# A change to a kernel

A Trainium2 kernel in raw Bass for eight cores. Each change is traced through the code before it is run; then its result is given, and at the end why.

## The inputs

From the reference program:

~~~python
D_MODEL = 1024
BATCH = 4
SEQ = 4096
DEPTH = 2
D_MIX = D_MODEL
N_MIXERS = 4
D_GROUP = D_MIX // N_MIXERS
HEADS_PER_MIXER = 4
HEAD_DIM = D_GROUP // HEADS_PER_MIXER
CHUNK = 128
CONF_KERNEL = 31
POOL_WINDOWS = (2, 4, 8, 16)
SHORT_KERNEL = 3
N_EXPERTS = 16
N_EXPERT_GROUPS = 4
EXPERTS_PER_GROUP = N_EXPERTS // N_EXPERT_GROUPS
TOP_K = 2
D_EXPERT = 512
D_IN_GMLP = 2 * D_GROUP
D_IN_CONF = 2 * D_GROUP
D_IN_POOL = D_GROUP
D_IN_SCONV = 3 * D_GROUP
D_IN = D_IN_GMLP + D_IN_CONF + D_IN_POOL + D_IN_SCONV
ALPHA = (2 * DEPTH) ** 0.25
BETA = (8 * DEPTH) ** -0.25
LN_EPS = 1e-5
RMS_EPS = 1e-6
kernel_name = "hybrid_gmlp_conformer_pool_shortconv_sharedrouter_moe"
def setup_inputs(seed: int = 0) -> dict:
    key = jax.random.key(seed)
    ks = jax.random.split(key, 24)
    L = DEPTH
    def nrm(k, shape, scale):
        return jax.random.normal(k, shape, jnp.float32) * scale
    return {
        "x": nrm(ks[0], (BATCH, SEQ, D_MODEL), 1.0),
        "w_in": nrm(ks[1], (L, D_MODEL, D_IN), D_MODEL ** -0.5),
        "gm_ln_g": 1.0 + nrm(ks[2], (L, D_GROUP), 0.02),
        "gm_ln_b": nrm(ks[3], (L, D_GROUP), 0.02),
        "gm_w_s": nrm(ks[4], (L, HEADS_PER_MIXER, CHUNK, CHUNK), CHUNK ** -0.5),
        "gm_b_s": 1.0 + nrm(ks[5], (L, HEADS_PER_MIXER, CHUNK), 0.02),
        "cf_dw_w": nrm(ks[6], (L, CONF_KERNEL, D_GROUP), CONF_KERNEL ** -0.5),
        "cf_dw_b": nrm(ks[7], (L, D_GROUP), 0.02),
        "cf_ln_g": 1.0 + nrm(ks[8], (L, D_GROUP), 0.02),
        "cf_ln_b": nrm(ks[9], (L, D_GROUP), 0.02),
        "cf_pw": nrm(ks[10], (L, D_GROUP, D_GROUP), D_GROUP ** -0.5),
        "pool_w": nrm(ks[11], (L, len(POOL_WINDOWS), HEAD_DIM, HEAD_DIM), HEAD_DIM ** -0.5),
        "pool_scale": 1.0 + nrm(ks[12], (L, D_GROUP), 0.02),
        "sc_w": nrm(ks[13], (L, SHORT_KERNEL, D_GROUP), SHORT_KERNEL ** -0.5),
        "mix_norm_g": 1.0 + nrm(ks[14], (L, D_MIX), 0.02),
        "w_o": nrm(ks[15], (L, D_MIX, D_MODEL), BETA * D_MIX ** -0.5),
        "ln1_g": 1.0 + nrm(ks[16], (L, D_MODEL), 0.02),
        "ln1_b": nrm(ks[17], (L, D_MODEL), 0.02),
        "router_w": nrm(ks[18], (D_MODEL, N_EXPERTS), D_MODEL ** -0.5),
        "router_b": nrm(ks[19], (N_EXPERTS,), 0.01),
        "exp_w_gate": nrm(ks[20], (L, N_EXPERTS, D_MODEL, D_EXPERT), D_MODEL ** -0.5),
        "exp_w_up": nrm(ks[21], (L, N_EXPERTS, D_MODEL, D_EXPERT), D_MODEL ** -0.5),
        "exp_w_down": nrm(ks[22], (L, N_EXPERTS, D_EXPERT, D_MODEL), BETA * D_EXPERT ** -0.5),
        "ln2_g": 1.0 + nrm(ks[23], (L, D_MODEL), 0.02),
        "ln2_b": nrm(jax.random.fold_in(ks[23], 1), (L, D_MODEL), 0.02),
    }
~~~

## The kernel

This version passes the check below. Parts that the changes do not touch are left out, as marked.

~~~python
from contextlib import ExitStack
import numpy as np
import concourse.bass as bass
import concourse.mybir as mybir
from concourse.bass_utils import run_bass_kernel_spmd
F32 = mybir.dt.float32
BF16 = mybir.dt.bfloat16
I32 = mybir.dt.int32
ALU = mybir.AluOpType
AF = mybir.ActivationFunctionType
AX = mybir.AxisListType
_DSZ = {F32: 4, BF16: 2, I32: 4}
L = 2
D = 1024
NCORES = 8
SEQ = 4096
TM = 2048
HALO = 128
T = TM + HALO
NT = T // 128
NE = 16
# ... lines 22 to 26 left out
MBLOCKS = [(0, 384), (384, NB), (896, NB), (1408, NB), (1920, 256)]
CAP = 352
GW = 1056
PRE = [e for e in range(NE) if e % 2 == 0 or e == 1]
CT = 3
ROWS = [128, 128, 96]
assert sum(ROWS) == CAP
NSLOT = NE * CAP
# ... lines 35 to 51 left out
    def v(self, fn):
        return Ref(fn(self.ap), self.buf, self.box)
# ... lines 54 to 62 left out
        self.whole = False
# ... lines 64 to 72 left out
class View:
    def __init__(self, buf, f0, dtype, F):
        self.b = buf
        self.off = f0 * buf.esz
        self.esz = _DSZ[dtype]
        self.F = F
        self.ap = buf.h[:, f0:f0 + F * self.esz // buf.esz].bitcast(dtype)
    def __call__(self, f0=0, f1=None, p0=0, p1=128):
        if f1 is None:
            f1 = self.F
        assert 0 <= f0 < f1 <= self.F
        if self.b.whole:
            return Ref(self.ap[p0:p1, f0:f1], self.b, (0, self.b.P, 0, self.b.F * self.b.esz))
        return Ref(self.ap[p0:p1, f0:f1], self.b, (p0, p1, self.off + f0 * self.esz, self.off + f1 * self.esz))
class Dram:
    def __init__(self, ap, name):
        self.ap = ap
        self.name = name
        self.entries = {}
    def rows(self, a, c):
        return Ref(self.ap, self, (0, 1, a, c))
# ... lines 94 to 129 left out
    def __init__(self, E, fn, w, r, dma, cost, lat, tab=None, alts=None):
        self.E, self.fn, self.w, self.r, self.dma, self.cost, self.lat, self.tab = E, fn, w, r, dma, cost, lat, tab
# ... lines 132 to 145 left out
        for rf in op.r:
# ... lines 147 to 162 left out
        for rf in op.r:
# ... lines 164 to 168 left out
def arrange(ops, hop=0.12, dma_gbs=270.0):
# ... lines 170 to 185 left out
    order = []
# ... lines 187 to 202 left out
    while done < N:
# ... lines 204 to 262 left out
        for s in op.succs:
            o = ops[s]
            kind = o.preds[n]
# ... lines 266 to 286 left out
class Emitter:
# ... lines 288 to 294 left out
        self.sp = Eng("sp", nc.sync)
# ... lines 296 to 304 left out
        order, starts, span = arrange(ops)
# ... lines 306 to 313 left out
    def _collect(self, E, reads, writes, is_dma):
        need = {}
        for r in reads:
            rb = r.box
# ... lines 318 to 369 left out
    def dma(self, E, out, in_, semkey, w=(), r=(), group_left=0, size=None):
        self._dma(E, lambda e: e.dma_start(out=out, in_=in_), semkey, w, r, group_left, size)
    def scatter(self, out, idx, in_, semkey, w=(), r=(), group_left=0, size=None):
        self._dma(self.pool, lambda e: e.indirect_dma_start(
            out=out, out_offset=bass.IndirectOffsetOnAxis(ap=idx, axis=0), in_=in_, in_offset=None),
            semkey, w, r, group_left, size)
    def gather(self, out, in_, idx, semkey, w=(), r=(), group_left=0):
        self._dma(self.pool, lambda e: e.indirect_dma_start(
            out=out, out_offset=None, in_=in_, in_offset=bass.IndirectOffsetOnAxis(ap=idx, axis=0)),
            semkey, w, r, group_left)
    def gather_add(self, out, in_, idx, semkey, w=(), r=(), group_left=0):
        self._dma(self.pool, lambda e: e.indirect_dma_start(
            out=out, out_offset=None, in_=in_, in_offset=bass.IndirectOffsetOnAxis(ap=idx, axis=0),
            compute_op=ALU.add), semkey, w, r, group_left, 128 * 8192)
    def branch_in(self, tag, bufs):
        engs = [self.pe, self.act, self.dve, self.pool, self.sp]
        saved = [(E.sem, E.ticket, dict(E.seen)) for E in engs], [(b, dict(b.entries)) for b in bufs]
# ... lines 387 to 390 left out
    def branch_out(self, tag, saved, dkeys):
        engs = [self.pe, self.act, self.dve, self.pool, self.sp]
        for E in engs:
            for X in engs:
                if X.ticket and E.seen.get(X.sem, 0) < X.ticket:
                    E.e.wait_ge(self.sems[X.sem], X.ticket)
            for k in dkeys:
                if self.dma_count.get(k, 0) and E.seen.get(k, 0) < self.dma_count[k]:
                    E.e.wait_ge(self.sems[k], self.dma_count[k])
        for E, (sk, tk, seen) in zip(engs, saved[0]):
            E.sem, E.ticket, E.seen = sk, tk, seen
        for b, ent in saved[1]:
            b.entries = ent
    def _dma(self, E, start, semkey, w, r, group_left, size=None):
        if self.rec is not None:
            self.rec.append(lambda: self._dma(E, start, semkey, w, r, group_left, size))
            return None
        if self.prog is not None:
            self.prog.append(Op(E, start, tuple(w), tuple(r), (semkey, size or _bytes(E, w, r), group_left),
                                1.0 if E.name == "pool" else 0.1, 2.0))
            return None
        self._waits(E, self._collect(E, r, w, True))
        ins = start(E.e)
        c = self.dma_count.get(semkey, 0) + 16
        self.dma_count[semkey] = c
        ins.then_inc(self.sems[semkey], 16)
        self._record(r, w, semkey, c + 16 * group_left)
        self.n_inst += 1
        return ins
def build(n_layers=L, stop=None):
    nc = bass.Bass("TRN2", target_bir_lowering=False, dynamic_dma_scratch_size=4096)
    def din(name, shape):
        return nc.dram_tensor(name, list(shape), F32, kind="ExternalInput").ap()
    x_d = din("x", [T, D])
# ... lines 425 to 432 left out
    trash_d = din("trash", [128, 2 * NT])
    pp_d = din("pp", [L, 128, NPP])
    bc3_d = din("bc3", [L, 128, 768])
    lnp_d = din("lnp", [L, 128, 4096])
    gmwT_d = din("gmwT", [L, 128, 512])
    pbd_d = din("pbd", [L, 256, 128])
    wm_d = din("wm", [L, 128, 24576])
    cf_pw_d = din("cf_pw", [L, 256, 256])
    rw_d = din("router_w", [D, NE])
# ... lines 442 to 449 stand in the diff
    wmD = Dram(nc.dram_tensor("wm1", [128, 24576], BF16, kind="Internal").ap(), "wm1")
    with ExitStack() as st:
        allbufs = [xgD] + ygD + ewD + tok + [gtok, wmD]
        def sb(name, F, dt=F32, P=128):
            h = st.enter_context(nc.sbuf_tensor("s_" + name, [P, F], dt))
            bf = Buf(h, name, P, F, dt)
            allbufs.append(bf)
            return bf
        def ps(name, F, dt=F32):
            h = st.enter_context(nc.psum_tensor(name, [128, F], dt))
            bf = Buf(h, name, 128, F, dt)
            bf.whole = True
            allbufs.append(bf)
            return bf
        semnames = ["pe", "act", "dve", "pool", "sp", "dx0", "dx1", "dx2", "dx3", "dx4", "dc", "dpar",
                    "dwm0", "dwm1", "dwm2", "dwm3", "dwm4", "dwn0", "dwn1", "dwn2", "dwn3", "dwn4",
                    "dwg0", "dwu0", "dwd0", "dwg1", "dwu1", "dwd1",
                    "dwgp0", "dwup0", "dwdp0", "dwgp1", "dwup1", "dwdp1", "dout", "dln2", "drw", "dcp2", "dparp",
                    "dz", "dyz0", "dyz1", "dsc0", "dsc1", "dew0", "dew1", "dxg0", "dxg1", "dy0", "dy1", "dy2", "dy3",
                    ] + ["dg%d" % k for k in range(2 * NT)]
# ... lines 470 to 476 stand in the diff
        PE, ACT, DVE, POOL, SP = em.pe, em.act, em.dve, em.pool, em.sp
        xtok = sb("xtok", NT * D)
        xy = sb("xy", 12312, BF16)
        dgm = sb("dgm", 62 * 128, BF16)
        wbuf = sb("wbuf", 24576, BF16)
        lnp = sb("lnp", 4096)
        bc3 = sb("bc3", 768)
        ppb = sb("ppb", NPP)
        identb = sb("identb", 128, BF16)
        maskT = sb("maskT", 128)
        ones = sb("ones", 128)
        rcfix = sb("rcfix", 32)
        rbb = sb("rbb", NE)
        wmT = sb("wmT", 512, BF16)
        pwb = sb("pwb", 512, BF16)
        pbd = sb("pbd", 256, BF16)
        rwb = sb("rwb", 8 * NE, BF16)
        gtmp = sb("gtmp", 512)
        g1t = [sb("g1t%d" % k, 16) for k in range(L)]
        bcst = sb("bcst", NE)
# ... lines 497 to 500 left out
        scr = sb("scr", 7 * (NB + 30) + D)
        scrb = sb("scrb", 1536 + 4 * GW, BF16)
        HBW = 30 + NB + 2
        hbb = sb("hbb", 2 * HBW, BF16)
        sm = sb("sm", 308)
        cry = sb("cry", 38)
# ... lines 507 to 509 left out
        xrow = [[View(scrb, 1536 + t * GW, BF16, GW) for t in range(4)],
                [View(scr, XL0 + t * GW // 2, BF16, GW) for t in range(4)]]
        xrowf = [View(scrb, 1536, F32, 2 * GW), View(scr, XL0, F32, 2 * GW)]
        xbx = [View(scr, XB0 + k * D // 2, BF16, D) for k in range(2)]
        invw = lambda a=0, c=2, p0=0, p1=128: cry(34 + a, 34 + c, p0, p1)
        hflag, vmask = (lambda: cry(36, 37)), (lambda: cry(37, 38))
        cz = [cry(j * 15, j * 15 + 15) for j in range(2)]
        cc = [cry(30 + j * 2, 32 + j * 2) for j in range(2)]
        rb = sb("rb", 10 * 64)
# ... lines 519 to 524 stand in the diff
        mka = sb("mka", 144, BF16)
# ... lines 526 to 531 stand in the diff
        ybs = [(lambda a=0, c=D, p=128, k=k: scr(2 * CAP + k * D + a, 2 * CAP + k * D + c, 0, p)) for k in range(4)]
        def wmS(a=0, c=512):
            return gtmp(a, c)
        ACC = [lambda a, c, p0=0, p1=128, k=k: scr((AC0 + k) * SW + a, (AC0 + k) * SW + c, p0, p1) for k in range(2)]
        def S(i, f0=0, f1=SW, p0=0, p1=128):
            return scr(i * SW + f0, i * SW + f1, p0, p1)
        B = [ps("pb%d" % i, 512) for i in range(6)]
        pTs = [ps("pT%d" % i, 1024, BF16) for i in range(2)]
        rbank = View(pTs[0], 0, F32, 512)
# ... lines 541 to 551 left out
        def tt(E, out, a, b, op):
            em.op(E, lambda e: e.tensor_tensor(out=out.ap, in0=a.ap, in1=b.ap, op=op), w=[out], r=[a, b])
        def ts(E, out, a, s1, op0, s2=None, op1=None):
            rr = [a] + [s for s in (s1, s2) if isinstance(s, Ref)]
            a1 = s1.ap if isinstance(s1, Ref) else s1
            a2 = s2.ap if isinstance(s2, Ref) else s2
            if op1 is None:
                em.op(E, lambda e: e.tensor_scalar(out=out.ap, in0=a.ap, scalar1=a1, scalar2=None, op0=op0), w=[out], r=rr)
            else:
                em.op(E, lambda e: e.tensor_scalar(out=out.ap, in0=a.ap, scalar1=a1, scalar2=a2, op0=op0, op1=op1),
                      w=[out], r=rr)
        def stt(E, out, a, s, b, op0, op1):
            rr = [a, b] + ([s] if isinstance(s, Ref) else [])
            sv = s.ap if isinstance(s, Ref) else s
            em.op(E, lambda e: e.scalar_tensor_tensor(out=out.ap, in0=a.ap, scalar=sv, in1=b.ap, op0=op0, op1=op1),
                  w=[out], r=rr)
        def zero(rf):
            em.op(DVE, lambda e: e.memset(rf.ap, 0.0), w=[rf])
        VP, AD = (DVE, POOL), (ACT, DVE)
        def vt(out, a, b, op):
            em.op(VP, lambda e: (e.scalar_tensor_tensor(out=out.ap, in0=a.ap, scalar=1.0, in1=b.ap, op0=ALU.mult, op1=op)
                                 if e is DVE.e else e.tensor_tensor(out=out.ap, in0=a.ap, in1=b.ap, op=op)),
                  w=[out], r=[a, b])
# ... lines 575 to 591 left out
        def xtile(i, f0=0, f1=D):
            return xtok(i * D + f0, i * D + f1)
# ... lines 594 to 619 left out
        def xT_stages(scale0=None, alpha_after=False, pt_fixed=None, rows=None):
            rows = rows or xrow[0]
# ... lines 622 to 657 left out
        for n, (bf, d) in enumerate(cl):
            em.dma(SP, bf().ap, d, "dc", w=[bf()], group_left=len(cl) - 1 - n)
        def x_in(b, after=()):
            t0, nb = MBLOCKS[b]
            for i in range(t0 // 128, (t0 + nb) // 128):
                em.dma(SP, xtile(i).ap, x_d[i * 128:(i + 1) * 128, :], "dx%d" % b, w=[xtile(i), gtok.rows(i, i + 1)], r=after,
                       group_left=(t0 + nb) // 128 - 1 - i)
# ... lines 665 to 674 left out
        def load_layer_weights(l, tag="", only=None):
            for q in range(5):
                if only is not None and q not in only:
                    continue
                c0, c1 = WCUT[q], WCUT[q + 1]
                if l == 0:
                    em.dma(POOL, wbuf(c0, c1).ap, wm_d[l, :, c0:c1], "dwm%d" % q, w=[wbuf(c0, c1)])
                else:
                    em.dma(SP, wbuf(c0, c1).ap, wmD.ap[:, c0:c1], "dwn%d%s" % (q, tag), w=[wbuf(c0, c1)], r=[wmD.rows(0, 4)],
                           size=(c1 - c0) * 256)
        def load_layer_params(l):
# ... lines 686 to 694 left out
            for q in range(0, 62, 16):
# ... lines 696 to 698 left out
                wv_ = ppb(PP_DW + q, PP_DW + q + m).v(
                    lambda ap: ap.rearrange("p (k o) -> p k o", o=1).to_broadcast([128, m, 128]))
                tt(POOL, dst, idv, wv_, ALU.mult)
            tt(DVE, wmT().v(lambda ap: ap.rearrange("p (h t) -> p h t", h=4)),
               wmS().v(lambda ap: ap.rearrange("p (h t) -> p h t", h=4)),
               maskT().v(lambda ap: ap.rearrange("p (o t) -> p o t", o=1).to_broadcast([128, 4, 128])), ALU.mult)
            rwf, rwx, rwy = gtmp(0, 128), gtmp(128, 256), gtmp(256, 384)
            em.dma(SP, rwf.ap.rearrange("p (k n) -> p k n", k=8), rw_d.rearrange("(k p) n -> p k n", p=128), "drw", w=[rwf],
                   group_left=1)
            em.dma(SP, g1t[l]().ap, g1t_d[l], "drw", w=[g1t[l]()])
            k16 = lambda rf: rf.v(lambda ap: ap.rearrange("p (k n) -> p k n", n=NE))
            kb = lambda rf: rf.v(lambda ap: ap.rearrange("p (k o) -> p k o", o=1).to_broadcast([128, 8, NE]))
# ... lines 711 to 717 left out
        def cast_expert(l, e, after=()):
            for h in range(2):
                k = ncast[0] % NTOK
                ncast[0] += 1
                em.dma(POOL, ewD[l].ap[e, h * 64:(h + 1) * 64, :], ew_d[l, e, h * 64:(h + 1) * 64, :], "dew%d" % k,
                       w=[ewD[l].rows(2 * e + h, 2 * e + h + 1), tok[k].rows(0, 1)], r=after, size=64 * 12288 * 6)
        def load_expert(l, e, tag=""):
            s = e % 2
            base = s * 12288
            if tag or e not in PRE:
                for q in range(3):
                    em.dma(POOL, wbuf(base + q * 4096, base + (q + 1) * 4096).ap, ew_d[l, e, :, q * 4096:(q + 1) * 4096],
                           "dw%sp%d%s" % ("gud"[q], s, tag), w=[wbuf(base + q * 4096, base + (q + 1) * 4096)])
                return
            for q in range(3):
                em.dma(SP, wbuf(base + q * 4096, base + (q + 1) * 4096).ap, ewD[l].ap[e, :, q * 4096:(q + 1) * 4096],
                       "dw%s%d%s" % ("gud"[q], s, tag), w=[wbuf(base + q * 4096, base + (q + 1) * 4096)],
                       r=[ewD[l].rows(2 * e, 2 * e + 2)], size=128 * 4096 * 2)
        load_layer_weights(0)
        load_layer_params(0)
        def X_section(b):
            t0, nb = MBLOCKS[b]
            pipeline(list(range(t0 // 128, (t0 + nb) // 128)), xT_stages(pt_fixed=0, rows=xbx))
        x_in(2, [wbuf(16384, 24576)])
        for h in range(2):
            em.dma(SP, xgD.ap[0:NSLOT, h * GW // 4:(h + 1) * GW // 4].rearrange("(j p) d -> p j d", p=128),
                   gov(0, GW // 4).ap.rearrange("p (o d) -> p o d", o=1).to_broadcast([128, NSLOT // 128, GW // 4]), "dz",
# ... lines 745 to 754 stand in the diff
            k = ncast[0] % NTOK
            ncast[0] += 1
            em.dma(POOL, wmD.ap[h * 32:(h + 1) * 32, :], wm_d[1, h * 32:(h + 1) * 32, :], "dew%d" % k,
                   w=[wmD.rows(h, h + 1), tok[k].rows(0, 1)], r=[gtok.rows(NT - 1, NT)], size=32 * 24576 * 6)
        def win(kc, c0, c1):
            for (g0_, g1_) in WING:
                if g0_ <= c0 and c1 <= g1_:
                    o = g0_ * 8 + kc * (g1_ - g0_) - g0_
                    return wbuf(o + c0, o + c1)
        def wo(kc, c0, c1):
            return wbuf(16384 + kc * 1024 + c0, 16384 + kc * 1024 + c1)
# ... lines 766 to 770 left out
        def zmm(bank, t0, nb, col0):
            for kc in range(8):
                mm(bank(0, nb), win(kc, col0, col0 + 128), xT_tok(t0, nb, kc), kc == 0, kc == 7)
        def finish_dump():
            for i in range(1, NT):
                em.dma(SP, out_d[(i - 1) * 128:i * 128, :], xtile(i).ap, "dout", r=[xtile(i)])
            SP.e.wait_ge(sems["dout"], em.dma_count["dout"])
            build.stats = (em.n_inst, em.n_wait)
# ... lines 779 to 789 stand in the diff
                zero(hbb(j * HBW, j * HBW + 30))
                zero(cz[j])
                zero(cc[j])
            last = (l == n_layers - 1)
            def tiles_of(b):
                t0, nb = MBLOCKS[b]
                return list(range(1 if last and b == 0 else t0 // 128, (t0 + nb) // 128))
            def G_section(b):
                t0, nb = MBLOCKS[b]
                tiles = tiles_of(b)
                GS = 272
                def g_bufs(r):
# ... lines 802 to 805 left out
                    u_sb, vn, yg = sl[0](0, 256), sl[1](0, 256), sl[2](0, 256)
                    q = lambda a, c: sm(GS + a, GS + c)
                    vb = lambda a, c: scrb(1024 + a, 1024 + c)
                    return pUV, pS_, sl, u_sb, vn, yg, q, vb, pTs[1]
# ... lines 810 to 813 left out
                def g1(r, i):
                    pUV, pS_, sl, u_sb, vn, yg, q, vb, pT = g_bufs(r)
                    cpy(AD, gtmp(0, 512), pUV(0, 512))
                def g2(r, i):
                    pUV, pS_, sl, u_sb, vn, yg, q, vb, pT = g_bufs(r)
                    em.op(DVE, lambda e: e.bn_stats(out=q(0, 6).ap, in_=vn.ap), w=[q(0, 6)], r=[vn])
                    em.op(DVE, lambda e: e.bn_aggr(out=q(6, 8).ap, in_=q(0, 6).ap), w=[q(6, 8)], r=[q(0, 6)])
                    ts(DVE, q(8, 9), q(7, 8), LN_EPS, ALU.add)
                def g3(r, i):
                    pUV, pS_, sl, u_sb, vn, yg, q, vb, pT = g_bufs(r)
                    powm(q(9, 10), q(8, 9), 1)
                def g4(r, i):
                    pUV, pS_, sl, u_sb, vn, yg, q, vb, pT = g_bufs(r)
                    ts(DVE, vn, vn, q(6, 7), ALU.subtract, q(9, 10), ALU.mult)
                    tt(DVE, vn, vn, bc3(0, 256), ALU.mult)
                    tt(DVE, vb(0, 256), vn, bc3(256, 512), ALU.add)
                def g5(r, i):
                    pUV, pS_, sl, u_sb, vn, yg, q, vb, pT = g_bufs(r)
                    for h in range(4):
                        mm(pS_(64 * h, 64 * h + 64), wmT(128 * h, 128 * h + 128), vb(64 * h, 64 * h + 64), True, True)
                def g6(r, i):
                    pUV, pS_, sl, u_sb, vn, yg, q, vb, pT = g_bufs(r)
# ... lines 836 to 842 left out
                def g7(r, i):
                    pUV, pS_, sl, u_sb, vn, yg, q, vb, pT = g_bufs(r)
                    powm(q(19, 20), q(18, 19), 1)
                    stt(DVE, vb(256, 512), yg, q(19, 20), bc3(512, 768), ALU.mult, ALU.mult)
                def g8(r, i):
                    pUV, pS_, sl, u_sb, vn, yg, q, vb, pT = g_bufs(r)
# ... lines 849 to 861 left out
            def CPS_section(b):
                t0, nb = MBLOCKS[b]
# ... lines 864 to 975 left out
            def O0_section(b):
                t0, nb = MBLOCKS[b]
# ... lines 978 to 987 left out
            def A_section(b):
                tiles = tiles_of(b)
                rows = xrow[b == nblk - 1]
# ... lines 991 to 993 left out
            def R_section(b):
                tl_ = tiles_of(b)
                i0, nt = tl_[0], len(tl_)
                n = nt * NE
                bank = rbank
                col = lambda c, m: bank(c, c + m)
# ... lines 1000 to 1003 left out
                lg, sel, msk, eq1, eq2, tmp, wv, sv = [sl(k) for k in range(8)]
# ... lines 1005 to 1009 left out
                w2, ok2, g2, d2 = [rb(o + 16 * k, o + 16 * k + 2 * nt) for k in range(4)]
                k2 = lambda rf: rf.v(lambda ap: ap.rearrange("p (k i) -> p k i", k=2))
                p2 = lambda bf: bf(2 * i0, 2 * (i0 + nt)).v(lambda ap: ap.rearrange("p (i k) -> p k i", k=2))
# ... lines 1013 to 1031 left out
                tt(DVE, ing.v(lambda ap: ap.rearrange("p (t g) -> p t g", g=4)),
                   gs.v(lambda ap: ap.rearrange("p (t g) -> p t g", g=4)),
                   gmax.v(lambda ap: ap.rearrange("p (t o) -> p t o", o=1).to_broadcast([128, nt, 4])), ALU.is_equal)
                ts(DVE, ing, ing, 1.0, ALU.subtract, 1e30, ALU.mult)
                tt(DVE, v4(msk), v4(sel),
                   ing.v(lambda ap: ap.rearrange("p (g o) -> p g o", o=1).to_broadcast([128, nt * 4, 4])), ALU.add)
                rmax(m1, msk, NE)
                tt(DVE, v16(eq1), v16(msk), b16(m1), ALU.is_equal)
                stt(DVE, msk, eq1, -1e30, msk, ALU.mult, ALU.add)
                rmax(m1, msk, NE)
                tt(DVE, v16(eq2), v16(msk), b16(m1), ALU.is_equal)
                if i0 == 0:
                    for eq_ in (eq1, eq2):
                        h16 = eq_.v(lambda ap: ap[:, 0:NE])
                        ts(DVE, h16, h16, vmask(), ALU.mult)
                mk, ac, cum = mka(0, n), (lambda a, c: mka(64 + a, 64 + c)), mka(128, 144)
                tt(DVE, mk, eq1, eq2, ALU.add)
                for t in range(nt):
# ... lines 1050 to 1054 left out
                mm(col(64, n), trib(), mk, True, False)
                mm(col(64, n), onesb(), ac(0, n), False, True)
# ... lines 1057 to 1060 left out
                tt(DVE, la, la, lb, ALU.subtract)
                act(lb, la, AF.Tanh, scale=0.5)
                xr, xf = xrow[b == nblk - 1], xrowf[b == nblk - 1]
                def gcol(q):
                    rf = xf(0, nt * GW // 2).v(
                        lambda ap: ap.rearrange("p (t c) -> p t c", t=nt)[:, :, D // 2 + q:D // 2 + q + 1])
                    rf.box = xr[0](D, GW).box[:3] + (xr[nt - 1](D, GW).box[3],)
                    return rf
                c1 = lambda rf: rf.v(lambda ap: ap.rearrange("p (t o) -> p t o", o=1))
                ts(DVE, gcol(0), c1(lb), -0.5, ALU.mult, 0.5, ALU.add)
                cpy(DVE, gcol(1), c1(lb))
# ... lines 1072 to 1077 stand in the diff
                ts(DVE, wv, col(64, n), float(CAP), ALU.is_lt, 65536.0, ALU.mult)
                tt(DVE, wv, wv, sv, ALU.add)
                tt(DVE, tmp, eq1, wv, ALU.mult)
                rsum(w2.v(lambda ap: ap[:, 0:nt]), tmp)
                tt(DVE, tmp, eq2, wv, ALU.mult)
# ... lines 1083 to 1090 stand in the diff
                ge = tmp.v(lambda ap: ap[:, 0:2 * nt])
                tt(DVE, ge, g2, ok2, ALU.mult)
                tt(DVE, g2, g2, ge, ALU.subtract)
                tt(DVE, v16(eq1), v16(eq1), b16(g2.v(lambda ap: ap[:, 0:nt])), ALU.mult)
                tt(DVE, v16(eq2), v16(eq2), b16(g2.v(lambda ap: ap[:, nt:2 * nt])), ALU.mult)
                tt(DVE, gov(i0 * NE, (i0 + nt) * NE), eq1, eq2, ALU.add)
                for k in range(2):
                    for t in range(nt):
                        c = k * NT + i0 + t
                        ic = sci(2 * (i0 + t) + k, 2 * (i0 + t) + k + 1)
                        em.scatter(xgD.ap, ic.ap, xf(t * GW // 2, (t + 1) * GW // 2).ap, "dsc%d" % k,
                                   w=[xgD.rows(c, c + 1), xgD.rows(1000 + c, 1001 + c)],
                                   r=[xr[t](0, GW), ic], group_left=nt - 1 - t, size=128 * GW * 2)
# ... lines 1104 to 1118 stand in the diff
            enter = X_section if l == 0 else C_section
            enter(0)
            G_section(0)
            CPS_section(0)
            O0_section(0)
            em.op(DVE, lambda e: e.memset(mka(128, 144).ap, 0.0), w=[mka(128, 144)])
            for b in range(nblk):
                if b + 1 < nblk:
# ... lines 1127 to 1136 left out
            em.dma(SP, lnp(2048, 4096).ap, lnp_d[l, :, 2048:4096], "dln2", w=[lnp(2048, 4096)])
            load_expert(l, 0)
            load_expert(l, 1)
            yg = ygD[l]
            def x_load(e):
                s = e % 2
                em.dma(SP, xgG[s](0, 2 * 516).ap.rearrange("p (j d) -> p j d", j=2),
                       xgD.ap[e * CAP:e * CAP + 256, 0:516].rearrange("(j p) d -> p j d", p=128), "dxg%d" % s,
                       w=[xgS[s](0, 2 * 1032)], r=[xgD.rows(0, 2000)], group_left=1)
                em.dma(SP, xgG[s](2 * 516, 3 * 516, 0, 96).ap,
                       xgD.ap[e * CAP + 256:(e + 1) * CAP, 0:516], "dxg%d" % s,
                       w=[xgS[s](2 * 1032, 3 * 1032)], r=[xgD.rows(0, 2000)])
            def x_turn(e, q):
                s = e % 2
                pT = pTs[q % 2]
                for kl in range(2):
                    kc = 2 * q + kl
                    for j in range(CT):
                        nj = ROWS[j]
                        src = xgS[s](j * 1032 + kc * 128, j * 1032 + (kc + 1) * 128).v(lambda ap: ap[0:nj, :])
                        idn = identb(0, nj).v(lambda ap: ap[0:nj, :])
                        dst = pT(kl * CAP + j * 128, kl * CAP + j * 128 + nj)
                        em.op(PE, lambda e_, src=src, dst=dst, idn=idn: e_.transpose(out=dst.ap, in_=src.ap, identity=idn.ap),
                              w=[dst], r=[src, idn])
                for kl in range(2):
                    kc = 2 * q + kl
                    dst, src = xgT[s](kc * CAP, (kc + 1) * CAP), pT(kl * CAP, (kl + 1) * CAP)
                    sc, bi = g1t[l](kc, kc + 1), g1t[l](8 + kc, 9 + kc)
                    if q % 2 == 0:
# ... lines 1166 to 1177 stand in the diff
                x_turn(0, q)
            yi = 0
            for e_ in range(NE):
                s = e_ % 2
                base = s * 12288
                hb0 = s * 4 * CAP
                for fc in range(4):
                    pG = B[(fc % 2) * 2]
                    pU = B[(fc % 2) * 2 + 1]
                    for (pX, w0) in ((pG, base), (pU, base + 4096)):
                        for kc in range(8):
                            mm(pX(0, CAP), wbuf(w0 + kc * 512 + fc * 128, w0 + kc * 512 + (fc + 1) * 128),
                               xgT[s](kc * CAP, (kc + 1) * CAP), kc == 0, kc == 7)
                    sg = SG(fc % 2, CAP)
                    act(sg, pG(0, CAP), AF.Silu)
                    tt(DVE, scrb(hb0 + fc * CAP, hb0 + (fc + 1) * CAP), sg, pU(0, CAP), ALU.mult)
# ... lines 1194 to 1197 left out
                for j in range(CT):
                    nj = ROWS[j]
                    yb = ybs[yi % 4]
                    gate = gsl(s * CT + j, s * CT + j + 1, 0, nj)
                    for nh in range(2):
                        pY = B[4 + nh](0, 512, 0, nj)
                        for fc in range(4):
                            mm(pY, scrb(hb0 + fc * CAP + j * 128, hb0 + fc * CAP + j * 128 + nj),
                               wbuf(base + 8192 + fc * 1024 + nh * 512, base + 8192 + fc * 1024 + (nh + 1) * 512),
# ... lines 1207 to 1214 stand in the diff
                late = [i for i in (2 * e_, 2 * e_ + 1) if (1 if last else 0) <= i < NT]
                for st_ in ln_stages(0)[2:]:
                    for i in late:
                        st_(0, i)
# ... lines 1219 to 1225 stand in the diff
            over = nc.values_load(flag(l, l + 1, 0, 1).ap, min_val=0, max_val=1,
                                  skip_runtime_bounds_check_because="the comparison that writes it gives 0 or 1")
            tag = "_f%d" % l
# ... lines 1229 to 1234 stand in the diff
                    load_expert(l, 0, tag)
                    load_expert(l, 1, tag)
                    for e_ in range(NE):
                        base = (e_ % 2) * 12288
                        hb0 = (it % 2) * 4 * NB
                        for fc in range(4):
                            pG = B[(fc % 2) * 2]
                            pU = B[(fc % 2) * 2 + 1]
                            for (pX, w0) in ((pG, base), (pU, base + 4096)):
                                for kc in range(8):
                                    mm(pX(0, nb), wbuf(w0 + kc * 512 + fc * 128, w0 + kc * 512 + (fc + 1) * 128),
                                       xT_tok(t0, nb, kc), kc == 0, kc == 7)
# ... lines 1247 to 1249 left out
                        for i in tl:
                            c0 = i * 128 - t0
                            for nh in range(2):
                                pY = B[4 + nh]
                                for fc in range(4):
                                    mm(pY(), scrb(hb0 + fc * nb + c0, hb0 + fc * nb + c0 + 128),
                                       wbuf(base + 8192 + fc * 1024 + nh * 512, base + 8192 + fc * 1024 + (nh + 1) * 512),
                                       fc == 0, fc == 3)
                                stt(DVE, xtile(i, nh * 512, (nh + 1) * 512), pY(), gov(i * NE + e_, i * NE + e_ + 1),
                                    xtile(i, nh * 512, (nh + 1) * 512), ALU.mult, ALU.add)
                        it += 1
# ... lines 1261 to 1268 stand in the diff
            em.dma(SP, out_d[(i - 1) * 128:i * 128, :], xtile(i).ap, "dout", r=[xtile(i)])
        gbuf = [View(wbuf, k * 2 * D, F32, D) for k in range(12)]
        def f_gather(r, i):
# ... lines 1272 to 1279 stand in the diff
        pipeline(list(range(1, NT)), [f_gather, f_add] + ln_stages(2048) + [c_out])
        em.flush()
        SP.e.wait_ge(sems["dout"], em.dma_count["dout"])
        build.stats = (em.n_inst, em.n_wait)
        build.em = em
    return nc
_CACHE = {}
def _host_consts(half):
    ident = np.eye(128, dtype=np.float32)
    s = np.arange(128)
    maskT = (s[:, None] <= s[None, :]).astype(np.float32)
    wins = np.array([2, 4, 8, 16])
    p = np.arange(128)
    rcfix = np.zeros((128, 32), np.float32)
    invw = np.zeros((128, 2), np.float32)
    for j in range(2):
        w = wins[2 * j + (p // 64)].astype(np.float32)
        invw[:, j] = 1.0 / w
        t = np.arange(16, dtype=np.float32)[None, :]
        if half == 0:
            rcfix[:, j * 16:(j + 1) * 16] = 1.0 / np.minimum(t + 1.0, w[:, None])
        else:
            rcfix[:, j * 16:(j + 1) * 16] = 1.0 / w[:, None]
    hflag = np.full((128, 1), float(half), np.float32)
    vmask = hflag * (p[:, None] >= HALO - 32).astype(np.float32)
    return ident, maskT, rcfix, invw, hflag, vmask
def kernel(x, w_in, gm_ln_g, gm_ln_b, gm_w_s, gm_b_s, cf_dw_w, cf_dw_b, cf_ln_g, cf_ln_b, cf_pw, pool_w,
           pool_scale, sc_w, mix_norm_g, w_o, ln1_g, ln1_b, router_w, router_b, exp_w_gate, exp_w_up,
           exp_w_down, ln2_g, ln2_b):
    f = lambda a: np.ascontiguousarray(np.asarray(a, dtype=np.float32))
    x = f(x)
    pp = np.zeros((L, 128, NPP), np.float32)
    bc3 = np.zeros((L, 128, 768), np.float32)
    lnp = np.zeros((L, 128, 4096), np.float32)
    gmwT = np.zeros((L, 128, 512), np.float32)
    pbd = np.zeros((L, 256, 128), np.float32)
# ... lines 1316 to 1318 left out
    for l in range(L):
        for j in range(2):
            ch = slice(j * 128, (j + 1) * 128)
            pp[l, :, PP_DW + j * 31:PP_DW + (j + 1) * 31] = cf_dw_w[l][:, ch].T
# ... lines 1323 to 1326 left out
            pp[l, :, PP_SCW + j * 3:PP_SCW + (j + 1) * 3] = sc_w[l][:, ch].T
        for c in range(6):
            pp[l, :, PP_MG + c] = mix_norm_g[l][256 + c * 128:256 + (c + 1) * 128]
        pp[l, :, PP_BS:PP_BS + 4] = gm_b_s[l].T
# ... lines 1331 to 1333 left out
        lnp[l, :, 0:1024] = f(ln1_g)[l][None, :]
        lnp[l, :, 1024:2048] = f(ln1_b)[l][None, :]
        lnp[l, :, 2048:3072] = f(ln2_g)[l][None, :]
        lnp[l, :, 3072:4096] = f(ln2_b)[l][None, :]
        for h in range(4):
            gmwT[l, :, h * 128:(h + 1) * 128] = gm_w_s[l, h].T
        for g in range(4):
            c, q = g // 2, g % 2
# ... lines 1342 to 1348 stand in the diff
    for c0, c1 in WING:
        wm[:, :, c0 * 8:c1 * 8] = wi[:, :, :, c0:c1].reshape(L, 128, 8 * (c1 - c0))
    wm[:, :, 16384:] = f(w_o).reshape(L, 8, 128, D).transpose(0, 2, 1, 3).reshape(L, 128, 8192)
    ew = np.empty((L, NE, 128, 12288), np.float32)
    for q, w in enumerate((exp_w_gate, exp_w_up)):
        ew[:, :, :, q * 4096:(q + 1) * 4096] = f(w).reshape(L, NE, 8, 128, DE).transpose(0, 1, 3, 2, 4).reshape(L, NE, 128, 4096)
    ew[:, :, :, 8192:] = f(exp_w_down).reshape(L, NE, 4, 128, D).transpose(0, 1, 3, 2, 4).reshape(L, NE, 128, 4096)
    g1t = np.concatenate([f(ln1_g).reshape(L, 8, 128).transpose(0, 2, 1), f(ln1_b).reshape(L, 8, 128).transpose(0, 2, 1)], axis=2)
    shared = {
        "g1t": np.ascontiguousarray(g1t),
        "pp": pp, "bc3": bc3, "lnp": lnp, "gmwT": gmwT, "pbd": pbd, "rbb": rbb, "ebase": ebase, "trash": trash,
# ... lines 1360 to 1363 left out
    for c in range(NCORES):
        bi, half = c // 2, c % 2
        xc = np.zeros((T, D), np.float32)
# ... lines 1367 to 1376 left out
    out = np.zeros((4, SEQ, D), np.float32)
# ... lines 1378 to 1381 left out
~~~

## The check

Each version is built for the chip and then run in the instruction-level simulator with its race detector on. The run must end, and the outputs must be finite and agree with the reference within bounds. A version can fail by a data race, a semaphore race, a deadlock, NaN or inf, wrong values, a read of memory that it has not written, or a refusal by the build. The simulator fills memory that was never written with NaN and refuses most reads of bytes that still belong to an earlier tile. The race detector takes semaphore waits and drains, with what follows from them, as order. Queue order serves between TensorE's matmuls and transposes, except in the row-tile case below; on another engine it does not order a compute instruction's write after an earlier compute instruction's read, whatever the distance. It also counts as data races, when nothing orders them, two engines on one PSUM bank and 32-partition quadrant, reads included; two matmuls from different row tiles of one tiling mode into one bank and quadrant; and two Pool instructions in which different Q7 cores both read or both write the same 16 partitions, the cores being counted from each operand's start partition. A wait on an engine's compute instruction covers its earlier compute instructions. Most reads of SBUF or PSUM bytes last written under another tensor's name are refused, padding included.

## Change 1, to the kernel above

~~~diff
--- before.py
+++ after.py
@@ -442,8 +442,8 @@
     g1t_d = din("g1t", [L, 128, 16])
     ew_d = din("exp_w", [L, NE, 128, 12288])
     out_d = nc.dram_tensor("out", [TM, D], F32, kind="ExternalOutput").ap()
-    xgD = Dram(nc.dram_tensor("xg", [NSLOT + 2 * T, GW // 2], F32, kind="Internal").ap(), "xg")
-    ygD = [Dram(nc.dram_tensor("yg%d" % l, [NSLOT + 1, D], F32, kind="Internal").ap(), "yg%d" % l) for l in range(L)]
+    xgD = Dram(nc.dram_tensor("xg", [NSLOT + 2 * T + 2, GW // 2], F32, kind="Internal").ap(), "xg")
+    ygD = [Dram(nc.dram_tensor("yg%d" % l, [2 * T + 2, D], F32, kind="Internal").ap(), "yg%d" % l) for l in range(L)]
     ewD = [Dram(nc.dram_tensor("ew%d" % l, [NE, 128, 12288], BF16, kind="Internal").ap(), "ew%d" % l) for l in range(L)]
     tok = [Dram(None, "tok%d" % k) for k in range(NTOK)]
     gtok = Dram(None, "gtok")
@@ -470,7 +470,7 @@
         for l in range(L):
             semnames += [k + "_f%d" % l for k in ("pe", "act", "dve", "pool", "sp",
                                                   "dwgp0", "dwup0", "dwdp0", "dwgp1", "dwup1", "dwdp1",
-                                                  "dwn0", "dwn1", "dwn2", "dwn3", "dwn4")]
+                                                  "dwn0", "dwn1", "dwn2", "dwn3", "dwn4", "dzr")]
         sems = {k: st.enter_context(nc.semaphore(k)) for k in semnames}
         em = Emitter(nc, sems)
         em.prog = []
@@ -519,6 +519,7 @@
         gov = sb("gov", NT * NE)
         gai = sb("gai", 2 * NT, I32)
         gsl = sb("gsl", 6)
+        ysl = sb("ysl", 6, I32)
         sci = sb("sci", 2 * NT, I32)
         trash = sb("trash", 2 * NT)
         ebase = sb("ebase", NE)
@@ -526,6 +527,7 @@
         flag = sb("flag", L, I32)
         trib = sb("trib", 128, BF16)
         onesb = sb("onesb", 128, BF16)
+        cntn = lambda e: rb(8 * 64 + 48 + e, 8 * 64 + 49 + e)
         xgS = [(lambda a, c, o=o: xy(o + a, o + c)) for o in (6156, 0)]
         xgG = [View(xy, o, F32, CT * 516) for o in (6156, 0)]
         xgT = [(lambda a, c, o=o: xy(o + a, o + c)) for o in (9252, 3096)]
@@ -745,10 +747,10 @@
                    w=[xgD.rows(1000 * h, 1000 * h + 1000)], r=[gov(), xtile(8)], group_left=1 - h, size=NSLOT * GW)
         x_in(3, [xgD.rows(0, 2000)])
         x_in(4, [xgD.rows(0, 2000)])
-        for l in range(L):
-            em.dma(SP, ygD[l].ap[NSLOT:NSLOT + 1, :].rearrange("p (h d) -> p h d", h=4),
-                   gov(0, 256, 0, 1).ap.rearrange("p (o d) -> p o d", o=1).to_broadcast([1, 4, 256]), "dyz%d" % l,
-                   w=[ygD[l].rows(NSLOT, NSLOT + 1)], r=[gov(), xtile(NT - 1)], size=4096)
+        for k in range(2):
+            em.dma(SP, ygD[0].ap[1 + k * (T + 1):129 + k * (T + 1), :].rearrange("p (h d) -> p h d", h=4),
+                   gov(0, 256).ap.rearrange("p (o d) -> p o d", o=1).to_broadcast([128, 4, 256]), "dyz0",
+                   w=[ygD[0].rows(NSLOT + k, NSLOT + k + 1)], r=[gov(), xtile(NT - 1)], group_left=1 - k, size=128 * 4096)
         for e in PRE:
             cast_expert(0, e, [gtok.rows(NT - 1, NT)])
         for h in range(4):
@@ -779,11 +781,13 @@
         if stop == "setup":
             finish_dump()
             return nc
+        def yrow(yg, k, i):
+            r0 = 1 + k * (T + 1) + i * 128
+            return yg.ap[r0:r0 + 128, :]
         def c_gather(k, i, yg):
             c = k * NT + i
-            gc = gai(2 * i + k, 2 * i + k + 1)
-            em.gather_add(xtile(i).ap, yg.ap, gc.ap, "dg%d" % (i + NT * k), w=[xtile(i), gtok.rows(i, i + 1)],
-                          r=[yg.rows(0, NSLOT + 1), gc, xtile(i)])
+            em._dma(POOL, lambda e: e.dma_start(out=xtile(i).ap, in_=yrow(yg, k, i), accum_op=ALU.add), "dg%d" % c,
+                    [xtile(i), gtok.rows(i, i + 1)], [yg.rows(0, NSLOT + 2), xtile(i), gtok.rows(0, 4)], 0, 128 * 8192)
         nblk = len(MBLOCKS)
         for l in range(n_layers):
             for j in range(2):
@@ -1072,6 +1076,8 @@
                 tt(DVE, v16(tmp), v16(eq1), e16(ebase()), ALU.mult)
                 rsum(la, tmp)
                 cpy(DVE, gcol(2), c1(la))
+                tr0 = trash(2 * i0, 2 * (i0 + nt)).v(lambda ap: ap.rearrange("p (i k) -> p i k", k=2)[:, :, 0:1])
+                ts(DVE, gcol(3), tr0, 1.0 - NSLOT, ALU.add)
                 ts(DVE, g2.v(lambda ap: ap[:, 0:nt]), lb, 0.5, ALU.mult, 0.5, ALU.add)
                 ts(DVE, g2.v(lambda ap: ap[:, nt:2 * nt]), lb, -0.5, ALU.mult, 0.5, ALU.add)
                 stt(DVE, v16(sv), v16(col(64, n)), float(CAP - 1), e16(ebase()), ALU.min, ALU.add)
@@ -1083,8 +1089,9 @@
                 rsum(w2.v(lambda ap: ap[:, nt:2 * nt]), tmp)
                 ts(DVE, ok2, w2, 65536.0, ALU.is_ge)
                 stt(DVE, w2, ok2, -65536.0, w2, ALU.mult, ALU.add)
-                stt(DVE, sv.v(lambda ap: ap[:, 0:2 * nt]), w2, -float(NSLOT), ok2, ALU.add, ALU.mult)
-                ts(DVE, p2(gai), k2(sv.v(lambda ap: ap[:, 0:2 * nt])), float(NSLOT), ALU.add)
+                nok = sv.v(lambda ap: ap[:, 0:2 * nt])
+                ts(DVE, nok, ok2, -1.0, ALU.mult, 1.0, ALU.add)
+                stt(DVE, p2(gai), p2(trash), 1.0 - NSLOT, k2(nok), ALU.add, ALU.mult)
                 tt(DVE, k2(d2), k2(w2), p2(trash), ALU.subtract)
                 tt(DVE, d2, d2, ok2, ALU.mult)
                 tt(DVE, p2(sci), k2(d2), p2(trash), ALU.add)
@@ -1104,15 +1111,25 @@
                 if b == len(MBLOCKS) - 1:
                     mm(col(128, NE), onesb(), cum, True, True)
                     rmax(m1.v(lambda ap: ap[:, 0:1]), col(128, NE), NE)
+                    ts(DVE, rb(8 * 64 + 48, 9 * 64), col(128, NE), float(NSLOT), ALU.add)
                     ts(DVE, flag(l, l + 1), m1.v(lambda ap: ap[:, 0:1]), float(CAP), ALU.is_gt)
             def C_section(b):
                 t0, nb = MBLOCKS[b]
                 tiles = list(range(t0 // 128, (t0 + nb) // 128))
                 pipeline(tiles, ln_stages(2048) + xT_stages(scale0=hflag(), pt_fixed=0, rows=xbx))
             if l > 0:
+                stg = [View(wbuf, 16384 + k * 2 * D, F32, D) for k in range(4)]
+                for i in range(4):
+                    for k in range(2):
+                        c, g = k * NT + i, stg[(2 * i + k) % 4]
+                        em.dma(SP, g().ap, yrow(ygD[l - 1], k, i), "dg%d" % c, w=[g(), gtok.rows(i, i + 1)],
+                               r=[ygD[l - 1].rows(0, NSLOT + 2)])
+                    for k in range(2):
+                        vt(xtile(i), stg[(2 * i + k) % 4](), xtile(i), ALU.add)
+                load_layer_weights(l, only=[4])
                 for (t0, nb) in MBLOCKS:
                     for k in range(2):
-                        for i in range(t0 // 128, (t0 + nb) // 128):
+                        for i in range(max(4, t0 // 128), (t0 + nb) // 128):
                             c_gather(k, i, ygD[l - 1])
                 for e_ in PRE:
                     cast_expert(l, e_, [gtok.rows(NT - 1, NT)])
@@ -1166,12 +1183,19 @@
                         act(dst, src, AF.Identity, bias=bi, scale=sc)
                     else:
                         ts(DVE, dst, src, sc, ALU.mult, bi, ALU.add)
-                if q < CT:
-                    j, nj = q, ROWS[q]
-                    gv = [xgG[s](j * 516 + 512 + c, j * 516 + 513 + c).v(lambda ap: ap[0:nj, :]) for c in range(3)]
-                    gs_ = gsl(s * CT + j, s * CT + j + 1, 0, nj)
+                if q < 2:
+                    j0, nj, m = (0, 128, 2) if q == 0 else (2, ROWS[2], 1)
+                    cols = xgG[s](j0 * 516, (j0 + m) * 516)
+                    gv = [cols.v(lambda ap, c=c: ap[0:nj, :].rearrange("p (j d) -> p j d", j=m)[:, :, 512 + c:513 + c])
+                          for c in range(4)]
+                    o1 = lambda rf: rf.v(lambda ap: ap.rearrange("p (j o) -> p j o", o=1))
+                    gs_, ys_ = [o1(bf(s * CT + j0, s * CT + j0 + m, 0, nj)) for bf in (gsl, ysl)]
                     stt(DVE, gs_, gv[2], float(e * CAP), gv[1], ALU.is_equal, ALU.mult)
                     tt(DVE, gs_, gs_, gv[0], ALU.add)
+                    ts(DVE, gv[2], gv[2], float(e * CAP), ALU.is_equal, -float(T + 1), ALU.mult)
+                    stt(DVE, gv[2], gv[2], float(T + 1), gv[3], ALU.add, ALU.add)
+                    tr0 = trash(2 * j0, 2 * (j0 + m), 0, nj).v(lambda ap: ap.rearrange("p (i k) -> p i k", k=2)[:, :, 0:1])
+                    stt(DVE, ys_, tr0, cntn(e).v(lambda ap: ap[0:nj, :]), gv[2], ALU.is_lt, ALU.mult)
             x_load(0)
             x_load(1)
             for q in range(4):
@@ -1207,8 +1231,9 @@
                                fc == 0, fc == 3)
                         ts(DVE, yb(nh * 512, (nh + 1) * 512, nj), pY, gate, ALU.mult)
                     r0 = e_ * CAP + j * 128
-                    em.dma(SP, yg.ap[r0:r0 + nj, :], yb(0, D, nj).ap, "dy%d" % (yi % 4), w=[yg.rows(r0, r0 + nj)],
-                           r=[yb(0, D, nj)])
+                    ic = ysl(s * CT + j, s * CT + j + 1, 0, nj)
+                    em.scatter(yg.ap, ic.ap, yb(0, D, nj).ap, "dy%d" % (yi % 4), w=[yg.rows(r0, r0 + nj)],
+                               r=[yb(0, D, nj), ic, yg.rows(NSLOT, NSLOT + 2)], size=nj * 4096)
                     yi += 1
                 if e_ + 2 < NE:
                     load_expert(l, e_ + 2)
@@ -1219,7 +1244,7 @@
                 if e_ == 9 and not last:
                     load_layer_params(l + 1)
             if not last:
-                load_layer_weights(l + 1)
+                load_layer_weights(l + 1, only=range(4))
             em.flush()
             for E in (PE, ACT, DVE, POOL, SP):
                 em._waits(E, em._collect(E, [flag(l, l + 1, 0, 1)], [], True))
@@ -1229,6 +1254,11 @@
             with nc.If(over != 0):
                 saved = em.branch_in(tag, allbufs)
                 it = 0
+                zero(ybs[0]())
+                for c in range(2 * NT):
+                    ic = gai(c, c + 1)
+                    em.scatter(yg.ap, ic.ap, ybs[0]().ap, "dzr" + tag, w=[yg.rows(c, c + 1)], r=[ybs[0](), ic],
+                               group_left=2 * NT - 1 - c)
                 for b, (t0, nb) in enumerate(MBLOCKS):
                     tl = tiles_of(b)
                     pipeline(tl, xT_stages(alpha_after=True))
@@ -1261,8 +1291,8 @@
                         if e_ + 2 < NE:
                             load_expert(l, e_ + 2, tag)
                 if not last:
-                    load_layer_weights(l + 1, tag)
-                em.branch_out(tag, saved, ["dw%sp%d%s" % (k, s_, tag) for k in "gud" for s_ in range(2)] + ["dwn%d%s" % (q, tag) for q in range(5)])
+                    load_layer_weights(l + 1, tag, range(4))
+                em.branch_out(tag, saved, ["dw%sp%d%s" % (k, s_, tag) for k in "gud" for s_ in range(2)] + ["dwn%d%s" % (q, tag) for q in range(5)] + ["dzr" + tag])
             nc.end_ifs()
             em.prog = []
         def c_out(r, i):
@@ -1272,8 +1302,7 @@
             for k in range(2):
                 c = k * NT + i
                 g = gbuf[(r % 6) * 2 + k]
-                gc = gai(2 * i + k, 2 * i + k + 1)
-                em.gather(g().ap, yg.ap, gc.ap, "dg%d" % c, w=[g()], r=[yg.rows(0, NSLOT + 1), gc])
+                em.dma(SP, g().ap, yrow(yg, k, i), "dg%d" % c, w=[g()], r=[yg.rows(0, NSLOT + 2)])
         def f_add(r, i):
             for k in range(2):
                 vt(xtile(i), gbuf[(r % 6) * 2 + k](), xtile(i), ALU.add)
@@ -1342,7 +1371,7 @@
             pbd[l, c * 128 + q * 64:c * 128 + (q + 1) * 64, q * 64:(q + 1) * 64] = pool_w[l, g]
     ebase = np.zeros((128, NE), np.float32) + (np.arange(NE) * CAP)[None, :].astype(np.float32)
     trash = np.zeros((128, 2 * NT), np.float32) + NSLOT
-    trash += (np.arange(NT)[:, None] * 128 + np.arange(2)[None, :] * T).reshape(1, 2 * NT) + np.arange(128)[:, None]
+    trash += (np.arange(NT)[:, None] * 128 + np.arange(2)[None, :] * (T + 1)).reshape(1, 2 * NT) + np.arange(128)[:, None]
     rbb = np.ascontiguousarray(np.broadcast_to(f(router_b)[None, :], (128, NE))).astype(np.float32)
     wm = np.empty((L, 128, 24576), np.float32)
     wi = f(w_in).reshape(L, 8, 128, 2048).transpose(0, 2, 1, 3)
~~~

### Trace

1. Hunks in order.
- `xgD` gains 2 rows; `ygD` becomes [2T+2, D] = 4354 rows in token order.
- New semaphores `dzr_f0`, `dzr_f1`.
- New I32 buffer `ysl`, 6 columns.
- `cntn(e)` is `rb` column 560+e.
- Zero fill: only `ygD[0]`, rows 1..128 and 2178..2305, on `dyz0`, boxes NSLOT and NSLOT+1.
- `yrow`; `c_gather` becomes a plain accumulating Pool DMA.
- `gcol(3)` gets the token's row; `gai` gets the row of pairs that hold no slot (`ok2` = 0: overflowed or masked), else 0.
- Counts plus NSLOT go to `rb(560, 576)`.
- Layer 1: tiles 0..3 are staged in `wbuf(16384, 24576)`; weight piece 4 loads afterwards.
- `x_turn` forms `gsl` and `ysl` in two calls and rewrites `gv[2]` in place.
- The expert store becomes a scatter on `dy0..dy3`.
- Branch: zero scatter on `dzr`; weight pieces 0..3 only.
- `f_gather` is a plain SP DMA; host `trash` steps by T+1.

2. Index arithmetic. NSLOT = 5632, T = 2176, NT = 17. `trash[p, 2i+k]` = 5632 + 128i + 2177k + p, at most 9984, inside the 9986 rows of `xgD`. `gcol(3)` = 128i + p + 1. In `x_turn`, `(gv[2] == e*CAP) * -2177`, plus 2177, plus `gv[3]`, gives 1+token for the first choice and 2178+token for the second. `yrow(yg, k, i)` starts at 1 + 2177k + 128i, which agrees. The highest row is 4353 of 4354. The `gai` value for an overflowed pair is `trash` - 5631, the same row.

3. Validity. In the last `stt`, `tr0` = 5632 + 128j + p is compared `is_lt` with 5632 + count(e). Slots 0..count-1 keep their row; every other slot gets index 0. For q = 1, j0 = 2 on 96 partitions gives slots 256..351. The `gsl` columns j = 0, 1, 2 are all written by q = 0 and 1. The `xgG` row has 516 floats, so column 515 is loaded by `x_load`. Scattered rows now carry it through `gcol(3)`, and empty slots hold the zero fill or finite layer-0 rows.

4. Does `rb(560, 576)` collide with router scratch? `sl` and `o` are left out. If `sl(k)` is 64 wide, the eight arrays end at 512, and four 16-wide items from `o` could reach 576 with `d2` at 560. The write stands after the scatters of the last block, and `cntn` is read only in the expert phase. A shared column would be a tracked overwrite of dead data. All new elementwise instructions are on DVE through `ts` and `stt`, with `w` and `r` declared. The count write has one PSUM input, `col(128, NE)`, read just before by `rmax` on the same engine.

5. Are all read rows of `yg` written? Layer 0, tiles 1..16: every token has two choices and, without overflow, both rows are scattered. Tile 0 is masked by `vmask` (all zero for half 0, p < 96 for half 1), and its rows come from the zero fill, 1..128 and 2178..2305. The source `gov(0, 256)` fits in 272 columns. Layer 1 is last, `tiles_of(0)` starts at 1, and `f_gather` reads tiles 1..16 only, so `ygD[1]` needs no fill. Each expert scatter reads `yg.rows(NSLOT, NSLOT + 2)`, which orders it after the fill. Readers declare `rows(0, NSLOT + 2)`, covering every scatter box. Tile 0 has no unwritten read.

6. Staging in layer 1. `stg[k]` starts at 16384 + 2048k bf16 elements, and the fourth ends at 24576. i = 0 uses 0, 1; i = 1 uses 2, 3; i = 2 reuses 0, 1 after the `vt` reads, tracked by the `wbuf` box. `View` is a bitcast of the same handle, so the name is unchanged. `WCUT` is left out; the load of piece 4 follows the staging in program order with `w=[wbuf(c0, c1)]`. Semaphores `dg0..dg3` and `dg17..dg20` take one DMA each here (value 16), and a second in `f_gather` for i ≥ 1 (value 32), a whole layer later. `c_gather` writes and reads `xtile(i)`, so k = 1 waits for k = 0. Accumulation is issued from Pool, the queue the Trainium skill, "DMA: Bandwidth & Descriptors", requires for it.

7. The expert scatter, run by hand. Valid tokens per core are 2048 or 2080, so about 4096 to 4160 pairs over 16 experts: a mean near 258 against CAP = 352. The slots total 5632, so about 1500 are empty on each core. Expert 0 with count 258: j = 0 and j = 1 are full, and j = 2 has 94 slots with index 0. With 1500 empty slots and at most 352 per expert, at least five scatters write `yg` row 0, and in practice nearly all sixteen j = 2 scatters do, plus j = 1 for any expert below 256.

8. What orders two scatters that both write row 0? The declared write is `yg.rows(r0, r0 + nj)` with `r0 = e_ * CAP + j * 128`, disjoint for every (e, j), so no write-after-write edge is formed. The common `yg.rows(NSLOT, NSLOT + 2)` is only read. The remaining chain is the `yb` slot: yi = 3e + j, slot yi % 4. The j = 2 scatters have yi = 2, 5, 8, 11, ..., 47, on slots 2, 1, 0, 3, ..., 3. Scatter yi waits for the DVE `ts` into its own `yb`, which waits for scatter yi-4. Earlier DVE instructions add scatters yi-5 and older. So scatter 5 is ordered after scatters 1 and 0, and scatter 8 after 4 and older.

9. Is scatter 2 ordered before scatter 5 another way? Scatter 2 reads `ysl(2)` for s = 0. The next write of that column is `x_turn(2, 1)`, which waits for scatter 2. Its call site in the loop is left out (lines 1194 to 1197). If it runs within trip e = 1, ahead of the j loop, DVE has seen scatter 2 complete before it writes `yb` for yi = 5. That would order expert e against e+1, as long as there is an expert e+2, since DVE is in order and a wait on its instruction covers earlier ones. `arrange` may reorder, so this closure is likely but not shown. Step 8 alone therefore does not settle the j = 2 pairs.

10. Same expert, j = 1 and j = 2. For any expert with count below 256, both scatters write row 0, with yi consecutive, different slots, semaphores `dy(yi % 4)` and `dy((yi+1) % 4)`, and disjoint boxes. Both `ysl` columns are written beforehand. No printed line makes the second wait for the first. With a mean near 258 over 16 experts, 8 cores and 2 layers, many experts fall below 256. The Trainium skill, "DMA: Bandwidth & Descriptors", states that DMAs on one queue are not ordered in their writes and that only the completion semaphore orders them. Two unordered DRAM writes to row 0 follow. The same page also warns against repeated indices within one scatter, which every tile with two or more empty slots has. Row 0 is never read, so the values are unharmed.

11. Branch. It runs only if a count exceeds 352; its 34 scatters also send non-overflowed pairs to row 0 in one unordered group. It comes after the expert loop in any case.

12. Weighing. Indices, coverage, staging and semaphore counts close. The unordered writes to `yg` row 0 by consecutive scatters arise in layer 0 and depend only on counts below 256, which are close to certain. The uncertainty is whether the detector follows the actual rows of an indirect destination. The expected first failure is a data race; a pass is the alternative.

Verdict before the run: it fails with a data race (chance of passing: 36 in 100).

### Result

The version failed with a data race.

~~~text
RaceCondition: Single-core race (core 0)
WRITE(yg0) without proper synchronization with prior op WRITE(yg0) that updates dy0 to 32, but this WRITE only waited on dy0 >= 16. Both are SDMA packets (numbered per (queue, engine) ring, over the whole run, in the order their producers registered them): prior is packets on SWDGE queue 0 (qPoolDynamic) engines 9,10,11,12,13,14,15 (#72 on engine 0); current is packets on SWDGE queue 0 (qPoolDynamic) engines 0,1,2,3,4,5,6,7,8,9,10,11,12,13,14,15 (#74 on engine 0): the two DMAs spray these bytes over their engines differently (or the simulator does not know which engine moves which byte of one  [cut]
Prior Instruction I-5525 :  PL DMACopy out=[dt.float32@yg0_set:[[1024, 4354], [1, 1024]]] in=[dt.float32@s_scr_set+704:[[4818, 128], [1, 1024]], dt.int32@s_ysl_set+4:[[6, 128], [1, 1]], R[Pool_last_index]] queue=qPoolDynamic mode=Copy oob_is_err=True cce_op=AluOpType.bypass single_packet=False ant_dge_precooked=False  update:S[dy0]+=16
Current Instruction I-5590 :  PL DMACopy out=[dt.float32@yg0_set:[[1024, 4354], [1, 1024]]] in=[dt.float32@s_scr_set+1728:[[4818, 96], [1, 1024]], dt.int32@s_ysl_set+5:[[6, 96], [1, 1]], R[Pool_last_index]] queue=qPoolDynamic mode=Copy oob_is_err=True cce_op=AluOpType.bypass single_packet=False ant_dge_precooked=False  update:S[dy1]+=16
~~~

## Trying a fix

Step 10 found this fault. The prior write reads `ysl` column 4 and `scr` from 704: e_ = 1, j = 1, yi = 4, `dy0` to 32. The current one reads column 5 and 1728: j = 2, yi = 5, `dy1`. The message is cut; row 0 needs distinct dead rows, also in the branch.

~~~diff
--- before.py
+++ after.py
@@ -444,5 +444,5 @@
     out_d = nc.dram_tensor("out", [TM, D], F32, kind="ExternalOutput").ap()
     xgD = Dram(nc.dram_tensor("xg", [NSLOT + 2 * T + 2, GW // 2], F32, kind="Internal").ap(), "xg")
-    ygD = [Dram(nc.dram_tensor("yg%d" % l, [2 * T + 2, D], F32, kind="Internal").ap(), "yg%d" % l) for l in range(L)]
+    ygD = [Dram(nc.dram_tensor("yg%d" % l, [4 * T + 4, D], F32, kind="Internal").ap(), "yg%d" % l) for l in range(L)]
     ewD = [Dram(nc.dram_tensor("ew%d" % l, [NE, 128, 12288], BF16, kind="Internal").ap(), "ew%d" % l) for l in range(L)]
     tok = [Dram(None, "tok%d" % k) for k in range(NTOK)]
@@ -1091,6 +1091,6 @@
                 stt(DVE, w2, ok2, -65536.0, w2, ALU.mult, ALU.add)
                 nok = sv.v(lambda ap: ap[:, 0:2 * nt])
-                ts(DVE, nok, ok2, -1.0, ALU.mult, 1.0, ALU.add)
-                stt(DVE, p2(gai), p2(trash), 1.0 - NSLOT, k2(nok), ALU.add, ALU.mult)
+                ts(DVE, nok, ok2, float(2 * T + 2), ALU.mult, 1.0 - NSLOT, ALU.add)
+                tt(DVE, p2(gai), p2(trash), k2(nok), ALU.add)
                 tt(DVE, k2(d2), k2(w2), p2(trash), ALU.subtract)
                 tt(DVE, d2, d2, ok2, ALU.mult)
@@ -1194,7 +1194,10 @@
                     tt(DVE, gs_, gs_, gv[0], ALU.add)
                     ts(DVE, gv[2], gv[2], float(e * CAP), ALU.is_equal, -float(T + 1), ALU.mult)
-                    stt(DVE, gv[2], gv[2], float(T + 1), gv[3], ALU.add, ALU.add)
+                    dead = float(2 * T + 2 + s * CT * 128 - NSLOT)
+                    stt(DVE, gv[2], gv[2], float(T + 1) - dead, gv[3], ALU.add, ALU.add)
                     tr0 = trash(2 * j0, 2 * (j0 + m), 0, nj).v(lambda ap: ap.rearrange("p (i k) -> p i k", k=2)[:, :, 0:1])
-                    stt(DVE, ys_, tr0, cntn(e).v(lambda ap: ap[0:nj, :]), gv[2], ALU.is_lt, ALU.mult)
+                    tt(DVE, gv[2], gv[2], tr0, ALU.subtract)
+                    stt(DVE, gv[2], tr0, cntn(e).v(lambda ap: ap[0:nj, :]), gv[2], ALU.is_lt, ALU.mult)
+                    stt(DVE, ys_, tr0, dead, gv[2], ALU.add, ALU.add)
             x_load(0)
             x_load(1)
@@ -1258,5 +1261,6 @@
                 for c in range(2 * NT):
                     ic = gai(c, c + 1)
-                    em.scatter(yg.ap, ic.ap, ybs[0]().ap, "dzr" + tag, w=[yg.rows(c, c + 1)], r=[ybs[0](), ic],
+                    em.scatter(yg.ap, ic.ap, ybs[0]().ap, "dzr" + tag, w=[yg.rows(c, c + 1)],
+                               r=[ybs[0](), ic, yg.rows(2 * NT, NSLOT + 2)],
                                group_left=2 * NT - 1 - c)
                 for b, (t0, nb) in enumerate(MBLOCKS):
~~~

Dead slots get rows 4354 + 384s + 128j + p. The same rows return two experts later, after the DVE rewrite of that `ysl` column has waited for the old scatter. The branch uses distinct rows up to 8707 of 8708 and waits for the expert scatters. Risks are the larger `yg` tensors, two more DVE instructions per `x_turn` call, and a fault in layer 1's staging or accumulation that the run had not reached. A pass is somewhat likelier than not. Chance of passing: 64 in 100.

The patched version stopped with an error in the simulator.

~~~text
RuntimeError: Attempt to update semaphore #156 dg4 but it's being used by a software dma
~~~

### A second try, on top of the first

The race on `yg0` is no longer reported, and another fault that it hid shows. The new message refuses an update of `dg4`, semaphore #156, because a software DMA already uses it. For k = 0, i = 4 the count name is `dg%d` with 4. In layer 1 `c_gather` starts it from POOL, a software DMA. The changed `f_gather` then starts its plain load from SP on the same name, where the kernel before the change used Pool gathers in both places. Tiles 1 to 3 are staged from SP in layer 1, so theirs agree; every tile from 4 to 16 clashes, for both k. The SP loads need semaphores of their own. Twelve suffice, one per `gbuf` slot: a slot is loaded again only after its `f_add` reader has waited.

~~~diff
--- before.py
+++ after.py
@@ -467,5 +467,5 @@
                     "dwgp0", "dwup0", "dwdp0", "dwgp1", "dwup1", "dwdp1", "dout", "dln2", "drw", "dcp2", "dparp",
                     "dz", "dyz0", "dyz1", "dsc0", "dsc1", "dew0", "dew1", "dxg0", "dxg1", "dy0", "dy1", "dy2", "dy3",
-                    ] + ["dg%d" % k for k in range(2 * NT)]
+                    ] + ["dg%d" % k for k in range(2 * NT)] + ["df%d" % k for k in range(12)]
         for l in range(L):
             semnames += [k + "_f%d" % l for k in ("pe", "act", "dve", "pool", "sp",
@@ -1307,5 +1307,5 @@
                 c = k * NT + i
                 g = gbuf[(r % 6) * 2 + k]
-                em.dma(SP, g().ap, yrow(yg, k, i), "dg%d" % c, w=[g()], r=[yg.rows(0, NSLOT + 2)])
+                em.dma(SP, g().ap, yrow(yg, k, i), "df%d" % ((r % 6) * 2 + k), w=[g()], r=[yg.rows(0, NSLOT + 2)])
         def f_add(r, i):
             for k in range(2):
~~~

Every `df` semaphore is raised only by SP loads, with one load in flight per `gbuf` slot, so its increment stays ordered after the wait for the previous one. The semaphores kept for Pool no longer meet an SP load. The printed names come to 86 before the per-layer ones, 120 with them and 132 now; with #156 as the 57th, the last is #231, below 256. What remains open is a race or wrong values that the earlier stop hid. Chance of passing: 80 in 100.

The patched version passed the check.

The pass confirms both patches together and shows the chance's lean was right; the second patch was not run without the first, the overflow branch is not shown to have run, and the patched version was not run on a chip. For the check the patch cures both faults, at the price of `yg` tensors of 8708 rows in place of 4354 and twelve semaphores. "two more DVE instructions per `x_turn` call" is false: only calls with q < 2 gain them.

## Why change 1 failed

The deciding rule, in the Trainium skill, "DMA: Bandwidth & Descriptors": a shared queue does not order the writes of two DMAs, and the ordering that the page gives a kernel author is a wait on the first DMA's completion semaphore. Before the change each expert store wrote exactly the rows that its `w` declared, disjoint for every (e, j), so no order was needed.

The second rule comes from the second run: a semaphore that a software DMA uses may not be updated by a hardware DMA. Pool gathers on both sides had kept the `dg` names to one kind.

By the code, reads start at row 1 through `yrow`, so the colliding writes to row 0 would not alter a chip's output (not run).

On a chip. Only the checker objects to this; by the code and the pages no harm to the result on a chip follows (not run).

The trace in hindsight. The forecast was right. Step 10 decided it.

Step 4 is false in "All new elementwise instructions are on DVE through `ts` and `stt`": the staging adds go through `vt`, which may run on DVE or Pool, and the branch adds a memset through `zero`. The race does not depend on it.

Step 12 lets "semaphore counts close". The counts may, but no step asked which kind of DMA raises each semaphore. For tiles 4 to 16 `c_gather` is on Pool and `f_gather` on SP, under the same `dg` names, and the second run stopped there. Step 6 followed only the names of tiles 0 to 3.

The result fits step 12's open point that the detector follows indirect rows, though the message prints no row. The cross-expert order of step 9 was not settled by any run; the patched version does not need it, since successive experts have different dead rows. Steps 4, 6 and 9 rested on left-out lines (`sl`, `o`, `WCUT`, the `x_turn` call site); step 10's counts were estimated from the mean.

To carry over. When a plain store becomes an indirect scatter, compare the rows the index values can take with the box declared in `w`. A single dump row for empty slots may be written by several DMAs that no semaphore orders, so check that no two unordered DMAs can write the same row. When a DMA moves between Pool and SP, check also which DMAs share its semaphore.
